# A change to a kernel

A Trainium2 kernel in raw Bass. Each change is traced through the code before it is run; then its result is given, and at the end why.

## The inputs

From the reference program:

~~~python
D_MODEL = 1024
BATCH = 1
SEQ = 256
DEPTH = 2
GRID_W = 64
CTX_LEN = 256
N_HEADS = 16
N_KV_HEADS = 4
HEAD_DIM = 64
GROUP = N_HEADS // N_KV_HEADS
ROPE_THETA = 10000.0
ROPE_PAIRS_PER_AXIS = HEAD_DIM // 4
Q_BLOCK = 128
D_CONV = D_MODEL
CONV_K = 31
CONV_PAD = (CONV_K - 1) // 2
D_FF = 2816
N_EXPERTS = 8
TOP_K = 2
D_EXPERT = 3584
MOE_BLOCK = 128
N_BRANCHES = 2
N_MOD = 6
EPS = 1e-6
Q_W = N_HEADS * HEAD_DIM
KV_W = N_KV_HEADS * HEAD_DIM
OFF_K = Q_W
OFF_V = OFF_K + KV_W
OFF_CONV = OFF_V + KV_W
OFF_GATE = OFF_CONV + 2 * D_CONV
IN_W = OFF_GATE + N_BRANCHES * D_MODEL
N_DENSE = (DEPTH + 1) // 2
N_MOE = DEPTH // 2
kernel_name = "hybrid_gqa_conformer_moe_dit"
_drawn_inputs = setup_inputs
def setup_inputs(seed: int = 0) -> dict:
    key = jax.random.key(seed)
    ks = iter(jax.random.split(key, 40))
    def nrm(shape, scale):
        return jax.random.normal(next(ks), shape, jnp.float32) * scale
    def gain(shape):
        return 1.0 + nrm(shape, 0.02)
    D = D_MODEL
    return {
        "x": nrm((BATCH, SEQ, D), 1.0),
        "c": nrm((BATCH, D), 1.0),
        "ctx": nrm((BATCH, CTX_LEN, D), 1.0),
        "c_ctx": nrm((D,), 1.0),
        "w_ada": nrm((DEPTH, D, N_MOD * D), D ** -0.5),
        "b_ada": nrm((DEPTH, N_MOD * D), 0.02),
        "g_mix": gain((DEPTH, D)),
        "g_ffn": gain((DEPTH, D)),
        "w_in": nrm((DEPTH, D, IN_W), D ** -0.5),
        "q_norm": gain((DEPTH, HEAD_DIM)),
        "k_norm": gain((DEPTH, HEAD_DIM)),
        "w_attn_o": nrm((DEPTH, Q_W, D), Q_W ** -0.5),
        "conv_dw": nrm((DEPTH, CONV_K, D_CONV), CONV_K ** -0.5),
        "conv_b": nrm((DEPTH, D_CONV), 0.02),
        "conv_ln_g": gain((DEPTH, D_CONV)),
        "conv_ln_b": nrm((DEPTH, D_CONV), 0.02),
        "w_conv_o": nrm((DEPTH, D_CONV, D), D_CONV ** -0.5),
        "w_out": nrm((DEPTH, D, D), D ** -0.5),
        "w_ff_gate": nrm((N_DENSE, D, D_FF), D ** -0.5),
        "w_ff_up": nrm((N_DENSE, D, D_FF), D ** -0.5),
        "w_ff_down": nrm((N_DENSE, D_FF, D), D_FF ** -0.5),
        "w_router": nrm((N_MOE, D, N_EXPERTS), D ** -0.5),
        "b_router": nrm((N_MOE, N_EXPERTS), 0.01),
        "w_moe_gate": nrm((N_MOE, N_EXPERTS, D, D_EXPERT), D ** -0.5),
        "w_moe_up": nrm((N_MOE, N_EXPERTS, D, D_EXPERT), D ** -0.5),
        "w_moe_down": nrm((N_MOE, N_EXPERTS, D_EXPERT, D), D_EXPERT ** -0.5),
        "g_final": gain((D,)),
    }
def setup_inputs(seed=0):
    import zlib
    import numpy as np
    out = dict(_drawn_inputs(seed))
    spreads = {}
    factors = {'q_norm': 8.0,
     'k_norm': 8.0,
     'conv_b': 6.684,
     'conv_ln_g': 2.709,
     'conv_ln_b': 3.606,
     'g_final': 7.786,
     'b_router': 3.212}
    for name, (base, spread) in spreads.items():
        noise = np.random.default_rng([zlib.crc32(name.encode()), seed]).standard_normal(out[name].shape)
        drawn = base * np.exp(spread * noise) if base else spread * noise
        out[name] = __import__('jax').numpy.asarray(drawn.astype(out[name].dtype))
    for name, factor in factors.items():
        out[name] = (out[name] * factor).astype(out[name].dtype)
    return out
~~~

## The kernel

This version passes the check below. Parts that the changes do not touch are left out, as marked.

~~~python
import concourse.bass as bass
from concourse import mybir
from contextlib import ExitStack, contextmanager
import numpy as np
P = 128
D = 1024
SEQ = 256
CTX = 256
TOK = SEQ + CTX
DEPTH = 2
NH, NKV, HD = 16, 4, 64
HALF = HD // 2
GRID_W = 64
ROPE_THETA = 10000.0
TAPS, PAD = 31, 15
DFF = 2816
NE = 8
DE = 3584
NMOD = 6
EPS = 1e-6
KT = D // P
QW, KVW = NH * HD, NKV * HD
OFF_K, OFF_V, OFF_CONV = QW, QW + KVW, QW + 2 * KVW
OFF_GATE = OFF_CONV + 2 * D
FT = DFF // P
CC = 256
CHUNK = KT * CC
HP = NH // 2
ZW = SEQ + 2 * PAD
EC = 512
NC = DE // EC
# ... lines 32 to 44 stand in the diff
        PHASES += [("ffn_up", _l, 2 * DFF // CC), ("ffn_down", _l, 2 * KT)]
BASE, COUNT, _n = {}, {}, 0
for _name, _l, _c in PHASES:
    BASE[_name, _l], COUNT[_name, _l] = _n, _c
# ... lines 49 to 51 left out
class Chain:
    def __init__(self, eng, sem):
        self.eng, self.sem, self.base, self.k = eng, sem, 0, 0
    def step(self, ins):
        self.k += 1
        ins.then_inc(self.sem, 1)
    def wait(self, back=0):
        self.eng.wait_ge(self.sem, self.base + (self.k - back))
    def link(self, ins):
        self.step(ins)
        self.wait()
    @contextmanager
    def loop(self, start, stop, count):
        at = self.base + self.k
# ... lines 66 to 69 left out
        self.base, self.k = at + (stop - start) * count, 0
def build(nc, A, out_t):
    f32, f32r, i32 = mybir.dt.float32, mybir.dt.float32r, mybir.dt.int32
    ALU, ACT, AX = mybir.AluOpType, mybir.ActivationFunctionType, mybir.AxisListType
    ds = bass.ds
    with ExitStack() as ctx:
        def sb(name, shape, dt=f32):
            return ctx.enter_context(nc.sbuf_tensor(name, shape, dt))
        def sem(name):
            return ctx.enter_context(nc.semaphore(name))
# ... lines 80 to 83 left out
        ident = sb("ident", [P, P])
        mean_w = sb("mean_w", [P, 1])
        ones = sb("ones", [P, P])
        rope = sb("rope", [P, 2, 2, HALF])
        dw = sb("dw", [P, DEPTH, KT, TAPS])
# ... lines 89 to 101 stand in the diff
        diag = sb("diag", [P, TOK // P, P])
        ss = sb("ss", [P, 4 * NH])
        nbias = sb("nbias", [P, 4])
        rowsum = sb("rowsum", [P, 4])
        rinv = sb("rinv", [P, 2])
        top = -(-nc.sbuf_base // 64) * 64
        end = nc.sbuf_usable_end
        def at(name, offset, shape, dt=f32):
            assert offset + 4 * int(np.prod(shape[1:])) <= end, (name, offset)
            return nc.alloc_sbuf_tensor_at(name, shape, dt, offset=offset)
        KB = 1024
        h_hi = at("h_hi", top, [P, KT, TOK], f32r)
        h_lo = at("h_lo", top + 16 * KB, [P, KT, TOK], f32r)
        r1 = top + 32 * KB
        r2 = r1 + 4 * KT * 2 * ZW
        r3, r4, r5, r6 = (r2 + n * 16 * KB for n in (1, 2, 3, 4))
        normed = at("normed", r1, [P, KT, TOK])
        zpad = at("zpad", r1, [P, KT, 2, ZW])
        conv_sq = at("conv_sq", r1, [P, KT, TOK])
        z_hi = at("z_hi", r1, [P, KT, TOK], f32r)
        conv = at("conv", r2, [P, KT, TOK])
# ... lines 123 to 136 left out
        prob_t = at("prob_t", r6 + 8 * KB, [P, 2, 4, P])
        k_dup = at("k_dup", r6 + 4 * KB, [P, 4, NKV, 2, HD])
        ff_normed = at("ff_normed", r1, [P, KT, TOK])
# ... lines 140 to 146 stand in the diff
        moe_raw = at("moe_raw", e0, [P, MOE_RAW - 2, CHUNK])
        e1 = e0 + 32 * KB
        t_hi = at("t_hi", e1, [P, 2, D], f32r)
# ... lines 150 to 167 left out
        before = at("before", e3 + 64 + KB, [P, P])
# ... lines 169 to 185 left out
        ps = ctx.enter_context(nc.psum_tensor("ps", [P, 8, 512], f32))
        raw_loaded = [sem(f"raw_loaded{s}") for s in range(MOE_RAW)]
        hi_done = sem("hi_done")
        lo_done = sem("lo_done")
# ... lines 190 to 198 stand in the diff
        turn_done, turn_copied = sem("turn_done"), sem("turn_copied")
# ... lines 200 to 207 stand in the diff
        gu_hi_done, gu_ready = sem("gu_hi_done"), sem("gu_ready")
        moe_consts, moe_fills = sem("moe_consts"), sem("moe_fills")
        wr_hi_done, wr_ready, tok_turned, tok_copied, logit_done = (sem(n) for n in ("wr_hi_done", "wr_ready", "tok_turned", "tok_copied", "logit_done"))
        top_ready, top_exp, mask_ready, pos_done, route_ready = (sem(n) for n in ("top_ready", "top_exp", "mask_ready", "pos_done", "route_ready"))
        pick_ready, pick_g_ready, sent, xe_hi_done, xe_lo_done = (sem(n) for n in ("pick_ready", "pick_g_ready", "sent", "xe_hi_done", "xe_lo_done"))
        silu_done, hid_done, hid_turned, hu_hi_done, hu_lo_done = (sem(n) for n in ("silu_done", "hid_done", "hid_turned", "hu_hi_done", "hu_lo_done"))
        y_zeroed, y_copied, put_turned, put_copied, back_done, back_added = (sem(n) for n in ("y_zeroed", "y_copied", "put_turned", "put_copied", "back_done", "back_added"))
# ... lines 215 to 218 left out
        def src(name, l, i, s):
            def cols(w, c):
                return w.rearrange("(t p) c -> p t c", p=P)[:, :, ds(c, CC)]
            if name in ("ag_a", "ag_b"):
                first = OFF_CONV + (D // 2 if name == "ag_b" else 0)
                return cols(A["w_in"][l], i * CC + (first + D if s == 0 else first))
# ... lines 225 to 231 stand in the diff
                return cols(A["w_ff_up" if s else "w_ff_gate"][l // 2], i * CC)
            half = FT // 2
            w = A["w_ff_down"][l // 2].rearrange("(t p) c -> p t c", p=P)
            return w[:, s * half:(s + 1) * half, ds(i * P, P)]
        def as_chunk(name, buf):
# ... lines 237 to 242 stand in the diff
            a = slot_ % MOE_PARTS
            return (w_hi[:, a, :], w_lo[:, a, :]) if a < 2 else (w_hi_3[:], w_lo_3[:])
# ... lines 245 to 254 left out
        def step(l, u):
            nt = tokens(l) // P
            t = u % nt
            return u // nt, t, (range(4) if t < SEQ // P else range(2, 4))
        block = ctx.enter_context(nc.Block())
        @block.sync
        def _(sp):
            sp.dma_start(cvec[:, :, :], A["c_t"]).then_inc(c_loaded, 16)
            def load(name, l, i, wait=True):
                n = BASE[name, l] + 2 * i
                for s in range(2):
# ... lines 266 to 281 stand in the diff
            w_g, w_u, w_d = (A[n].rearrange("l e (t p) c -> (l e) p t c", p=P) for n in ("w_moe_gate", "w_moe_up", "w_moe_down"))
            def moe_load(e, q, j, slot_, w, row, rows, col, cols):
                sp.wait_ge(lo_done, q * MOE_N + (j + (DENSE_CHUNKS - MOE_RAW + 1)))
# ... lines 285 to 313 left out
        def _(pool):
            nc.gpsimd.memset(mean_w[:], 1.0 / D).then_inc(fills, 1)
            nc.gpsimd.memset(eps_t[:], EPS).then_inc(fills, 1)
            nc.gpsimd.memset(ones[:], 1.0).then_inc(fills, 1)
# ... lines 318 to 325 stand in the diff
                    act.wait_ge(mm_done, n - 1)
                nc.scalar.activation(w_hi[:, s, :], raw[:, s, :], ACT.Copy).then_inc(hi_done, 1)
            def phase(name, l, evacuate, start=0, stop=None):
                n0, pairs = BASE[name, l], COUNT[name, l] // 2
                stop = pairs if stop is None else stop
                last = (name, l) == LAST_PHASE and stop == pairs
                def body(i, more=True):
                    n = n0 + 2 * i
                    split(n + 1, 1, n0 // 2 + i, first=isinstance(n, int) and n == 0)
# ... lines 335 to 340 stand in the diff
                    start += 1
                if stop - last > start:
                    with act.Fori(start, stop - last) as i:
                        body(i)
                if last:
                    body(stop - 1, more=False)
            def none(i, n, s):
# ... lines 348 to 356 stand in the diff
                for k in range(KT):
                    act.wait_ge(unit_done, nrm * KT + k + 1)
# ... lines 359 to 365 stand in the diff
                for s in range(2):
                    act.wait_ge(evac[s], (BASE[name, l] + COUNT[name, l]) // 2)
# ... lines 368 to 386 stand in the diff
                    for b in range(nt // 2):
                        ins = nc.scalar.activation(q_tm[:, 2 * b:2 * b + 2, ds(i * (2 * CC) + s * CC, CC)],
                                                   ps[:, 2 * s + b, :].rearrange("p (t c) -> p t c", t=2), ACT.Copy)
                    ins.then_inc(evac[s], 1)
# ... lines 391 to 396 left out
                def e_ag(name):
                    def run(i, n, s):
# ... lines 399 to 448 left out
                def e_ga(i, n, s):
                    act.wait_ge(mm_done, n + 1)
                    act.wait_ge(sig_used, i * 2 + (4 * l + s) + 1)
                    nc.scalar.activation(sig[:, :, 0:T], ps[:, 2 * s:2 * s + 2, 0:T], ACT.Sigmoid).then_inc(evac[s], 1)
                def e_gc(i, n, s):
                    act.wait_ge(mm_done, n + 1)
                    nc.scalar.activation(gate_c[:, ds(i * 4 + 2 * s, 2), 0:T], ps[:, 2 * s:2 * s + 2, 0:T], ACT.Sigmoid).then_inc(evac[s], 1)
# ... lines 456 to 463 stand in the diff
                for k in range(KT):
                    act.wait_ge(cunit_done, l * KT + k + 1)
                    own.link(nc.scalar.activation(conv[:, k, 0:T], conv[:, k, 0:T], ACT.Silu,
                                                  bias=vecs[:, 4, l, k:k + 1], scale=vecs[:, 3, l, k:k + 1]))
                    nc.scalar.activation(z_hi[:, k, 0:T], conv[:, k, 0:T], ACT.Copy).then_inc(z_hi_done, 1)
                def e_co(i, n, s):
                    act.wait_ge(merged_done, i * 2 + (4 * l + s + 1) + 1)
                    nc.scalar.activation(m_hi[:, ds(i * 4 + 2 * s, 2), 0:T], merged[:, ds(i * 4 + 2 * s, 2), 0:T], ACT.Copy).then_inc(m_hi_done, 1)
# ... lines 472 to 488 stand in the diff
            nc.scalar.activation(wr_hi[:], wr[:], ACT.Copy).then_inc(wr_hi_done, 1)
            for g in range(8):
# ... lines 491 to 551 left out
            with act.Fori(0, FULL) as f:
# ... lines 553 to 556 left out
                    expert(f + NE, v)
                    copy_rows(v + 1, f * MOE_N + ((NE + 1) * MOE_N + DENSE_CHUNKS))
# ... lines 559 to 572 stand in the diff
                V.tensor_tensor(w_lo[:, s, :], raw[:, s, :], w_hi[:, s, :].bitcast(f32), ALU.subtract).then_inc(lo_done, 1)
            def phase(name, l, evacuate, start=0, stop=None, between=None, count=0):
                n0, pairs = BASE[name, l], COUNT[name, l] // 2
                stop = pairs if stop is None else stop
                last = (name, l) == LAST_PHASE and stop == pairs
                by = 2 if name == "ffn_down" else 1
                def body(i, more=True):
                    for b in range(by):
                        n = n0 + 2 * by * i + 2 * b
                        split(n + 1, 1)
                        evacuate(i * by + b, n, 0, b)
                        if between:
                            between(i, 0)
# ... lines 586 to 591 stand in the diff
                    with own.loop(start, stop // by - last, count) as i:
                        body(i)
                if last:
# ... lines 595 to 611 stand in the diff
                for k in range(KT + 2):
                    if k < KT:
                        V.tensor_tensor(buf[:, k, 0:T], x[:, k, 0:T], ps[:, 5, 0:T], ALU.mult).then_inc(unit_done, 1)
                    if k >= 2:
                        b = k - 2
                        dve.wait_ge(h_hi_done, nrm * KT + b + 1)
                        V.tensor_tensor(h_lo[:, b, 0:T], buf[:, b, 0:T], h_hi[:, b, 0:T].bitcast(f32), ALU.subtract).then_inc(h_ready, 1)
            for l in range(DEPTH):
# ... lines 620 to 629 stand in the diff
                    V.memset(zpad[:, :, g, 0:PAD], 0.0)
                    own.step(V.memset(zpad[:, :, g, PAD + SEQ:ZW], 0.0))
                def e_ag(name):
                    def run(i, n, s, b):
# ... lines 634 to 707 left out
                with own.loop(0, HP // 2, 2 * U + TAPS_ATT * S) as r:
# ... lines 709 to 719 left out
                    for w in range(2 * U):
# ... lines 721 to 729 left out
                        done = upto
# ... lines 731 to 740 left out
                def e_co(i, n, s, b):
# ... lines 742 to 748 left out
                    V.tensor_tensor(m_lo[:, ds(i * 4 + 2 * s, 2), 0:T], m, m_hi[:, ds(i * 4 + 2 * s, 2), 0:T].bitcast(f32), ALU.subtract).then_inc(m_ready, 1)
                def add_to_x(which, k, bank):
# ... lines 751 to 757 stand in the diff
                    for a in range(2):
                        ins = add_to_x(2, i * 4 + (2 * s + a), 2 * s + a)
                    ins.then_inc(evac[s], 1)
# ... lines 761 to 764 left out
                    taps(i * 2 + s, TAPS_AO, TAPS)
                    taps(i * 2 + (s + KT // 2), TAPS_AO2, TAPS)
# ... lines 767 to 779 stand in the diff
                for k in range(KT + 2):
                    if k < KT:
                        V.tensor_tensor(conv[:, k, 0:T], conv[:, k, 0:T], ps[:, 7, 0:T], ALU.mult).then_inc(cunit_done, 1)
# ... lines 783 to 789 left out
                if l % 2 == 0:
                    def e_up(i, n, s, b):
# ... lines 792 to 801 stand in the diff
                            add_to_x(5, i, 2 * b).then_inc(evac[b], 2)
                    phase("ffn_up", l, e_up)
# ... lines 804 to 872 left out
            def add_back(v):
                dve.wait_ge(back_added, v * 4 + 1)
                for a in range(4):
                    dve.wait_ge(back_done, v * 4 + (a + 1) + 1)
# ... lines 877 to 883 stand in the diff
                h = q * NC
                moe_split(n, 0, 0)
# ... lines 886 to 915 left out
            with dve.Fori(0, FULL) as f:
# ... lines 917 to 923 left out
                    add_back(v + 1)
# ... lines 925 to 930 stand in the diff
                V.scalar_tensor_tensor(out=x[:, k, 0:SEQ], in0=x[:, k, 0:SEQ], scalar=g_final[:, k:k + 1], in1=ps[:, 5, 0:SEQ],
                                       op0=ALU.mult, op1=ALU.mult).then_inc(out_ready, 1)
        @block.tensor
        def _(pe):
            mm = nc.tensor.matmul
# ... lines 936 to 944 left out
            def by_feature(xh, xl, T):
                def run(i, n, s, hi, lo, block_ready=None):
# ... lines 947 to 955 left out
            def by_token(tiles):
                def run(i, n, s, hi, lo, block_ready=None):
                    for t in range(tiles):
                        r = slice(t * P, (t + 1) * P)
                        out = ps[:, 2 * s + t // 2, t % 2 * CC:(t % 2 + 1) * CC]
                        for k in range(KT):
                            ins = three(out, [(h_hi[:, k, r], hi[:, k, :]), (h_hi[:, k, r], lo[:, k, :]), (h_lo[:, k, r], hi[:, k, :])],
# ... lines 963 to 969 stand in the diff
                    n = n0 + 2 * i
# ... lines 971 to 990 stand in the diff
                mm(ps[:, bank, 0:T], ones[:], diag[:, 0:T // P, :].rearrange("p t c -> p (t c)"), start=True, stop=True).then_inc(done, 1)
            def waits(sem_, base, blocks=1):
# ... lines 993 to 1026 stand in the diff
                        pe.wait_ge(turn_copied, tg - 1)
                    for b in range(4):
# ... lines 1029 to 1055 left out
                def weigh(g):
                    hp, u = divmod(g, U)
                    h2, t, keys = step(l, u)
                    kv = (2 * hp + h2) * NKV // NH
# ... lines 1060 to 1074 left out
                    if g % (2 * U) == 2 * U - 1:
                        weigh(g)
# ... lines 1077 to 1098 stand in the diff
                            pe.wait_ge(evac[b], ii * 2 + n0 // 2)
                            for s in range(2):
                                pe.wait_ge(lo_done, ii * 4 + (n0 + 2 * b + s + 1))
                                hi, lo = as_chunk("ffn_down", w_hi[:, s, :]), as_chunk("ffn_down", w_lo[:, s, :])
# ... lines 1103 to 1214 left out
            with pe.Fori(0, FULL) as f:
                used = pe.value_load(full_i[0:1, 1, ds(f, 1)], min_val=0, max_val=1)
                with pe.If(used > 0):
                    v = f * 2 + (NE + 1)
                    send(v)
                    expert(f + NE, v)
# ... lines 1221 to 1228 stand in the diff
    from concourse.bass_utils import run_bass_kernel_spmd as run
    a = {k: np.asarray(v) for k, v in inputs.items()}
    def c(v):
        return np.ascontiguousarray(v)
    def blocks(v):
        return c(np.moveaxis(v.reshape(*v.shape[:-1], -1, P), -1, 0))
# ... lines 1235 to 1237 left out
    rope = np.stack([np.cos(ang), np.sin(ang)]).astype(np.float32).reshape(2, SEQ // P, P, HALF).transpose(2, 0, 1, 3)
    arrays = {
        "x_t": c(a["x"][0].T), "ctx_t": c(a["ctx"][0].T),
        "c_t": c(np.stack([a["c"][0], a["c_ctx"]], -1).reshape(KT, P, 2).transpose(1, 0, 2)),
        "ident": np.eye(P, dtype=np.float32), "rope": c(rope),
        "dw": c(a["conv_dw"].transpose(0, 2, 1).reshape(DEPTH, KT, P, TAPS).transpose(2, 0, 1, 3)),
# ... lines 1244 to 1251 stand in the diff
        "before": np.triu(np.ones((P, P), np.float32), 1),
        "rank8": c(np.broadcast_to(np.arange(NE, 0, -1, dtype=np.float32), (P, NE))),
# ... lines 1254 to 1257 left out
    A = {k: nc.dram_tensor("in_" + k, v.shape, mybir.dt.from_np(v.dtype), kind="ExternalInput").ap() for k, v in arrays.items()}
# ... lines 1259 to 1262 left out
~~~

## The check

Each version is built for the chip and then run in the instruction-level simulator with its race detector on. The run must end, and the outputs must be finite and agree with the reference within bounds. A version can fail by a data race, a semaphore race, a deadlock, NaN or inf, wrong values, a read of memory that it has not written, or a refusal by the build. The simulator fills memory that was never written with NaN and refuses most reads of bytes that still belong to an earlier tile.

## Change 1, to the kernel above

~~~diff
--- before.py
+++ after.py
@@ -32,13 +32,16 @@
 TAPS_Q, TAPS_KV, TAPS_ATT = 8, 12, 24
 TAPS_AO = (TAPS_KV + TAPS) // 2
 TAPS_AO2 = (TAPS_ATT + TAPS) // 2
+ADA = NMOD * D // CC
+ADA_PHASES = {"ag_a": 0, "q": 2, "kv": 4, "ag_b": 5, "attn_o": 7, "ga": 9, "gc": 11}
+ADA_FIRST = ADA - 13
 MOE_RAW = 6
 MOE_N = 6 * NC
 MOE_PARTS = 3
 FULL = 2 * SEQ // (P + 1)
 PHASES = []
 for _l in range(DEPTH):
-    PHASES += [("ada", _l, NMOD * D // CC), ("ag_a", _l, D // CC), ("q", _l, QW // CC), ("kv", _l, 2), ("ag_b", _l, D // CC),
+    PHASES += [("ag_a", _l, D // CC), ("q", _l, QW // CC), ("kv", _l, 2), ("ag_b", _l, D // CC),
                ("attn_o", _l, D // CC), ("ga", _l, D // CC), ("gc", _l, D // CC), ("conv_o", _l, D // CC),
                ("w_out", _l, D // CC)]
     if _l % 2 == 0:
@@ -89,13 +92,11 @@
         vecs = sb("vecs", [P, 5, DEPTH, KT])
         g_final = sb("g_final", [P, KT])
         qk_gain = sb("qk_gain", [P, 2, DEPTH, HD])
-        b_ada = sb("b_ada", [P, DEPTH, NMOD * KT])
+        b_ada = sb("b_ada", [P, DEPTH * NMOD * KT])
         cvec = sb("cvec", [P, KT, 2])
         cs = sb("cs", [P, KT, 2])
-        cs_split = sb("cs_split", [P, KT, 4], f32r)
-        pair_sum = sb("pair_sum", [4, 2])
-        ada_row = sb("ada_row", [4, 2, CC])
-        mods = sb("mods", [P, NMOD * KT, 2])
+        ada_row_0 = sb("ada_row_0", [2, CC])
+        mods = sb("mods", [P, DEPTH * NMOD * KT, 2])
         scale1 = sb("scale1", [P, KT, 2])
         eps_t = sb("eps_t", [P, 1])
         col = sb("col", [P, TOK // P])
@@ -140,7 +141,10 @@
         gu_hi = at("gu_hi", r1, [P, FT, TOK], f32r)
         gu_lo = at("gu_lo", r1 + FT * 2 * KB, [P, FT, TOK], f32r)
         ff_silu = at("ff_silu", r1 + FT * 4 * KB, [P, 2, TOK])
-        ff_gu = at("ff_gu", r1 + FT * 4 * KB + 4 * KB, [P, 2, TOK])
+        ada_raw = at("ada_raw", r1 + 94 * KB, [P, CHUNK])
+        ada_row_1 = at("ada_row_1", r4, [2, CC])
+        ada_row = (ada_row_0, ada_row_1)
+        ada_first = at("ada_first", r3, [P, 2, CHUNK])
         w_hi_3 = at("w_hi_3", top, [P, CHUNK], f32r)
         w_lo_3 = at("w_lo_3", top + 16 * KB, [P, CHUNK], f32r)
         e0 = r1 + 16 * KB
@@ -190,9 +194,10 @@
         mm_done = sem("mm_done")
         evac = [sem("evac0"), sem("evac1")]
         c_loaded, consts_loaded, x_loaded, fills = (sem(n) for n in ("c_loaded", "consts_loaded", "x_loaded", "fills"))
-        cs_done, cs_hi_done, cs_ready = (sem(n) for n in ("cs_done", "cs_hi_done", "cs_ready"))
-        ada_turned, scale_ready = sem("ada_turned"), sem("scale_ready")
-        sq_done, ms_done, std_done = (sem(n) for n in ("sq_done", "ms_done", "std_done"))
+        cs_done = sem("cs_done")
+        ada_first_loaded = [sem("ada_first_loaded0"), sem("ada_first_loaded1")]
+        ada_loaded, ada_done, ada_copied, ada_turned, mods_done = (sem(n) for n in ("ada_loaded", "ada_done", "ada_copied", "ada_turned", "mods_done"))
+        sq_done, sum_done, ms_done, std_done = (sem(n) for n in ("sq_done", "sum_done", "ms_done", "std_done"))
         diag_done, spread_done = sem("diag_done"), sem("spread_done")
         unit_done, h_hi_done, h_ready = (sem(n) for n in ("unit_done", "h_hi_done", "h_ready"))
         qk_sq, qk_ss, qk_std, qk_ready = (sem(n) for n in ("qk_sq", "qk_ss", "qk_std", "qk_ready"))
@@ -200,8 +205,8 @@
         score_done, nbias_done, exp_done, prob_done = (sem(n) for n in ("score_done", "nbias_done", "exp_done", "prob_done"))
         pt_done, pt_copied, pv_done = (sem(n) for n in ("pt_done", "pt_copied", "pv_done"))
         o_hi_done, o_lo_done = sem("o_hi_done"), sem("o_lo_done")
-        conv_done, mean_done, mean_diag, mean_spread, cent_done, csq_done, var_done = (
-            sem(n) for n in ("conv_done", "mean_done", "mean_diag", "mean_spread", "cent_done", "csq_done", "var_done"))
+        csum_done, csum_spread, cent_done, csq_done, csq_sum, var_done = (
+            sem(n) for n in ("csum_done", "csum_spread", "cent_done", "csq_done", "csq_sum", "var_done"))
         cstd_done, var_diag, var_spread = (sem(n) for n in ("cstd_done", "var_diag", "var_spread"))
         cunit_done, z_hi_done, z_ready = (sem(n) for n in ("cunit_done", "z_hi_done", "z_ready"))
         sig_used, merged_done, m_hi_done, m_ready = (sem(n) for n in ("sig_used", "merged_done", "m_hi_done", "m_ready"))
@@ -225,7 +230,7 @@
             first = {"q": 0, "kv": OFF_K, "ga": OFF_GATE, "gc": OFF_GATE + D}
             if name in first:
                 return cols(A["w_in"][l], i * (2 * CC) + (first[name] + s * CC))
-            square = {"ada": "w_ada", "attn_o": "w_attn_o", "conv_o": "w_conv_o", "w_out": "w_out"}
+            square = {"attn_o": "w_attn_o", "conv_o": "w_conv_o", "w_out": "w_out"}
             if name in square:
                 return cols(A[square[name]][l], i * (2 * CC) + s * CC)
             if name == "ffn_up":
@@ -237,6 +242,10 @@
             if name == "ffn_down":
                 return buf[:, 0:FT // 2 * P].rearrange("p (t c) -> p t c", c=P)
             return buf.rearrange("p (t c) -> p t c", c=CC)
+        def ada_number(name, l, i):
+            if name in ADA_PHASES:
+                return i + (l * ADA + ADA_FIRST + ADA_PHASES[name])
+            return i + (l + 1) * ADA if name == "ffn_up" else None
         def moe_slot(slot_):
             return raw[:, slot_, :] if slot_ < 2 else moe_raw[:, slot_ - 2, :]
         def moe_parts(slot_):
@@ -266,16 +275,36 @@
                     if wait:
                         sp.wait_ge(lo_done, n + (s - 1))
                     sp.dma_start(as_chunk(name, raw[:, s, :]), src(name, l, i, s)).then_inc(raw_loaded[s], 16)
+            def ada_load(l, jl, dst, loaded):
+                w = A["w_ada"][l].rearrange("(t p) c -> p t c", p=P)
+                sp.dma_start(dst.rearrange("p (t c) -> p t c", c=CC), w[:, :, ds(jl * CC, CC)]).then_inc(loaded, 16)
+            def load_beside(name, l, i):
+                j = ada_number(name, l, i)
+                if j is not None:
+                    sp.wait_ge(ada_done, j)
+                    if name == "ffn_up":
+                        ada_load(l + 1, i, ada_raw[:], ada_loaded)
+                    else:
+                        ada_load(l, i + (ADA_FIRST + ADA_PHASES[name]), ada_raw[:], ada_loaded)
             for name, l, chunks in PHASES:
                 if BASE[name, l] == 0:
-                    load(name, l, 0, wait=False)
-                    for dst, nm in ((ident, "ident"), (rope, "rope"), (dw, "dw"), (vecs, "vecs"), (g_final, "g_final"),
-                                    (qk_gain, "qk_gain"), (b_ada, "b_ada"), (pair_sum, "pair_sum")):
-                        sp.dma_start(dst[:], A[nm]).then_inc(consts_loaded, 16)
-                    sp.dma_start(x[:, :, 0:SEQ], A["x_t"].rearrange("(k p) t -> p k t", p=P)).then_inc(x_loaded, 16)
-                    sp.dma_start(x[:, :, SEQ:TOK], A["ctx_t"].rearrange("(k p) t -> p k t", p=P)).then_inc(x_loaded, 16)
+                    for j in range(ADA_FIRST):
+                        if j >= 2:
+                            sp.wait_ge(ada_done, j - 1)
+                        ada_load(0, j, ada_first[:, j % 2, :], ada_first_loaded[j % 2])
+                        if j == ADA_FIRST - 3:
+                            load(name, l, 0, wait=False)
+                        if j != 1:
+                            continue
+                        for dst, nm in ((ident, "ident"), (rope, "rope"), (dw, "dw"), (vecs, "vecs"), (g_final, "g_final"),
+                                        (qk_gain, "qk_gain"), (b_ada, "b_ada")):
+                            sp.dma_start(dst[:], A[nm]).then_inc(consts_loaded, 16)
+                        sp.dma_start(x[:, :, 0:SEQ], A["x_t"].rearrange("(k p) t -> p k t", p=P)).then_inc(x_loaded, 16)
+                        sp.dma_start(x[:, :, SEQ:TOK], A["ctx_t"].rearrange("(k p) t -> p k t", p=P)).then_inc(x_loaded, 16)
+                    load_beside(name, l, 0)
                 with sp.Fori(1 if BASE[name, l] == 0 else 0, chunks // 2) as i:
                     load(name, l, i)
+                    load_beside(name, l, i)
             sp.wait_ge(mm_done, DENSE_CHUNKS)
             for dst, nm in ((wr, "w_router"), (b_router, "b_router"), (iota, "iota"), (before, "before"), (rank8, "rank8")):
                 sp.dma_start(dst[:], A[nm]).then_inc(moe_consts, 16)
@@ -318,8 +347,7 @@
         @block.scalar
         def _(act):
             own = Chain(act, act_own)
-            for s_ in (gu_hi_done, put_copied):
-                act.nop().then_inc(s_, 1)
+            act.nop().then_inc(put_copied, 1)
             def split(n, s, pair, first=False):
                 act.wait_ge(raw_loaded[s], pair * 16 + 16)
                 if not first:
@@ -335,6 +363,9 @@
                     evacuate(i, n, 0)
                     if more:
                         split(n + 2, 0, n0 // 2 + 1 + i)
+                    j = ada_number(name, l, i)
+                    if j is not None:
+                        ada_copy(j)
                     evacuate(i, n + 1, 1)
                 if n0 == 0:
                     body(start)
@@ -348,9 +379,12 @@
                 pass
             act.wait_ge(c_loaded, 16)
             nc.scalar.activation(cs[:], cvec[:], ACT.Silu).then_inc(cs_done, 1)
-            act.wait_ge(cs_done, 1)
-            nc.scalar.activation(cs_split[:, :, 0:2], cs[:], ACT.Copy).then_inc(cs_hi_done, 1)
-            split(0, 0, 0, first=True)
+            def ada_copy(j, b=0):
+                act.wait_ge(ada_done, j + 1)
+                nc.scalar.activation(ada_row[b][:], ps[0:2, 4 + b, 0:CC], ACT.Copy).then_inc(ada_copied, 1)
+            def squares(dst, src_, T, done):
+                for k in range(KT):
+                    nc.scalar.activation(dst[:, k, 0:T], src_[:, k, 0:T], ACT.Square).then_inc(done, 1)
             def norm(nrm, l, T, shift, buf):
                 act.wait_ge(ms_done, nrm + 1)
                 nc.scalar.activation(col[:, 0:T // P], ps[:, 5, 0:T // P], ACT.Sqrt, bias=eps_t[:, 0:1]).then_inc(std_done, 1)
@@ -359,7 +393,7 @@
                     for g in range(T // SEQ):
                         seg_ = slice(g * SEQ, (g + 1) * SEQ)
                         own.step(nc.scalar.activation(buf[:, k, seg_], buf[:, k, seg_], ACT.Identity,
-                                                      bias=mods[:, shift * KT + k, g:g + 1], scale=scale1[:, k, g:g + 1]))
+                                                      bias=mods[:, (l * NMOD + shift) * KT + k, g:g + 1], scale=scale1[:, k, g:g + 1]))
                     own.wait()
                     nc.scalar.activation(h_hi[:, k, 0:T], buf[:, k, 0:T], ACT.Copy).then_inc(h_hi_done, 1)
             def whole(name, l):
@@ -368,19 +402,18 @@
             for l in range(DEPTH):
                 T = tokens(l)
                 nt = T // P
-                def e_ada(i, n, s):
-                    act.wait_ge(mm_done, n + 1)
-                    a = i * 2 + (s - 1 + l * COUNT["ada", l])
-                    if not (l == 0 and isinstance(i, int) and i == 0):
-                        act.wait_ge(ada_turned, a)
-                    nc.scalar.activation(ada_row[:, s, :], ps[0:4, 2 * s, 0:CC], ACT.Copy).then_inc(evac[s], 1)
                 if l == 0:
+                    for j in range(ADA_FIRST // 2):
+                        ada_copy(j, j % 2)
                     act.wait_ge(x_loaded, 32)
                     act.wait_ge(fills, 3)
                 else:
-                    whole(*PHASES[[p[:2] for p in PHASES].index(("ada", l)) - 1][:2])
-                nc.scalar.activation(normed[:], x[:], ACT.Square).then_inc(sq_done, 1)
-                phase("ada", l, e_ada)
+                    whole(*PHASES[[p[:2] for p in PHASES].index(("ag_a", l)) - 1][:2])
+                squares(normed, x, TOK, sq_done)
+                if l == 0:
+                    for j in range(ADA_FIRST // 2, ADA_FIRST):
+                        ada_copy(j, j % 2)
+                    split(0, 0, 0, first=True)
                 norm(2 * l, l, TOK, 0, normed)
                 def e_q(i, n, s):
                     act.wait_ge(mm_done, n + 1)
@@ -456,8 +489,9 @@
                 phase("attn_o", l, none)
                 phase("ga", l, e_ga)
                 phase("gc", l, e_gc, 0, 1)
-                act.wait_ge(cent_done, l + 1)
-                nc.scalar.activation(conv_sq[:, :, 0:T], conv[:, :, 0:T], ACT.Square).then_inc(csq_done, 1)
+                for k in range(KT):
+                    act.wait_ge(cent_done, l * KT + k + 1)
+                    nc.scalar.activation(conv_sq[:, k, 0:T], conv[:, k, 0:T], ACT.Square).then_inc(csq_done, 1)
                 phase("gc", l, e_gc, 1, 2)
                 act.wait_ge(var_done, l + 1)
                 nc.scalar.activation(col[:, 0:nt], ps[:, 7, 0:nt], ACT.Sqrt, bias=eps_t[:, 0:1]).then_inc(cstd_done, 1)
@@ -472,17 +506,17 @@
                 phase("conv_o", l, e_co)
                 phase("w_out", l, none)
                 whole("w_out", l)
-                nc.scalar.activation(ff_normed[:, :, 0:T], x[:, :, 0:T], ACT.Square).then_inc(sq_done, 1)
+                squares(ff_normed, x, T, sq_done)
                 norm(2 * l + 1, l, T, 3, ff_normed)
                 if l % 2 == 0:
                     def e_up(i, n, s):
                         act.wait_ge(mm_done, n + 1)
                         if s == 0:
-                            act.wait_ge(evac[1], i + BASE["ffn_up", l] // 2)
+                            act.wait_ge(gu_ready, i + 1)
                             nc.scalar.activation(ff_silu[:], ps[:, 0:2, :], ACT.Silu).then_inc(evac[0], 1)
                         else:
                             act.wait_ge(evac[1], i + (BASE["ffn_up", l] // 2 + 1))
-                            nc.scalar.activation(gu_hi[:, ds(i * 2, 2), :], ff_gu[:], ACT.Copy).then_inc(gu_hi_done, 1)
+                            nc.scalar.activation(gu_hi[:, ds(i * 2, 2), :], ff_silu[:], ACT.Copy).then_inc(gu_hi_done, 1)
                     phase("ffn_up", l, e_up)
                     phase("ffn_down", l, none)
             act.wait_ge(moe_consts, 16 * 5)
@@ -559,14 +593,14 @@
                 with act.Else():
                     act.nop()
             act.wait_ge(x_final, 1)
-            nc.scalar.activation(ff_normed[:, :, 0:SEQ], x[:, :, 0:SEQ], ACT.Square).then_inc(sq_done, 1)
+            squares(ff_normed, x, SEQ, sq_done)
             act.wait_ge(ms_done, 2 * DEPTH + 1)
             nc.scalar.activation(col[:, 0:SEQ // P], ps[:, 5, 0:SEQ // P], ACT.Sqrt, bias=eps_t[:, 0:1]).then_inc(std_done, 1)
         @block.vector
         def _(dve):
             own = Chain(dve, dve_own)
             V = nc.vector
-            for s_ in (sig_used, merged_done, hid_done, back_added):
+            for s_ in (sig_used, merged_done, gu_ready, hid_done, back_added):
                 dve.nop().then_inc(s_, 1)
             def split(n, s):
                 dve.wait_ge(hi_done, n + 1)
@@ -586,6 +620,9 @@
                         if more:
                             split(n + 2, 0)
                         evacuate(i * by + b, n + 1, 1, b)
+                        j = ada_number(name, l, i)
+                        if j is not None:
+                            ada_add(j)
                         if between:
                             between(i, 1)
                 if stop // by - last > start:
@@ -595,17 +632,35 @@
                     body(stop - 1, more=False)
             def none(i, n, s, b):
                 pass
-            dve.wait_ge(cs_hi_done, 1)
-            V.tensor_tensor(cs_split[:, :, 2:4], cs[:], cs_split[:, :, 0:2].bitcast(f32), ALU.subtract).then_inc(cs_ready, 1)
-            split(0, 0)
-            dve.wait_ge(consts_loaded, 8 * 16)
+            dve.wait_ge(consts_loaded, 7 * 16)
+            def ada_add(j):
+                dve.wait_ge(ada_turned, j + 1)
+                V.tensor_tensor(mods[:, ds(j * 2, 2), :], ps[:, 6, 0:4].rearrange("p (t c) -> p t c", c=2),
+                                b_ada[:, ds(j * 2, 2)].unsqueeze(2).to_broadcast([P, 2, 2]), ALU.add).then_inc(mods_done, 1)
+            acc = diag.rearrange("p t c -> p (t c)")
+            def sum_blocks(buf, T, ready, base, done):
+                for k in range(1, KT):
+                    if ready:
+                        dve.wait_ge(ready, base + k + 1)
+                    if k > 1:
+                        own.wait()
+                    own.step(V.tensor_tensor(acc[:, 0:T], buf[:, 0, 0:T] if k == 1 else acc[:, 0:T], buf[:, k, 0:T], ALU.add))
+                own.wait()
+                V.memset(rinv[:], 0.0).then_inc(done, 1)
             def make_diag(done, value, T):
                 dve.wait_ge(done, value)
                 own.link(V.reciprocal(col[:, 0:T // P], col[:, 0:T // P]))
                 return V.tensor_tensor(diag[:, 0:T // P, :], ident[:].unsqueeze(1).to_broadcast([P, T // P, P]),
                                        col[:, 0:T // P].unsqueeze(2).to_broadcast([P, T // P, P]), ALU.mult)
             def norm(nrm, l, T, which, scale, buf):
-                own.step(V.scalar_tensor_tensor(out=scale1[:], in0=mods[:, scale * KT:(scale + 1) * KT, :], scalar=1.0,
+                sum_blocks(buf, T, sq_done, nrm * KT, sum_done)
+                if nrm == 0:
+                    for j in range(ADA_FIRST // 2, ADA_FIRST):
+                        ada_add(j)
+                    split(0, 0)
+                row = (l * NMOD + scale) * KT
+                dve.wait_ge(mods_done, l * ADA + (ADA_FIRST if scale == 1 else ADA))
+                own.step(V.scalar_tensor_tensor(out=scale1[:], in0=mods[:, row:row + KT, :], scalar=1.0,
                                                 in1=vecs[:, which, l, :].unsqueeze(2).to_broadcast([P, KT, 2]), op0=ALU.add, op1=ALU.mult))
                 make_diag(std_done, nrm + 1, T).then_inc(diag_done, 1)
                 dve.wait_ge(spread_done, nrm + 1)
@@ -620,10 +675,9 @@
                 T = tokens(l)
                 nt = T // P
                 S = T // SEQ
-                phase("ada", l, none)
-                dve.wait_ge(ada_turned, (l + 1) * COUNT["ada", l])
-                own.link(V.tensor_tensor(mods[:], ps[:, 4, 0:2 * NMOD * KT].rearrange("p (t c) -> p t c", c=2),
-                                         b_ada[:, l, :].unsqueeze(2).to_broadcast([P, NMOD * KT, 2]), ALU.add))
+                if l == 0:
+                    for j in range(ADA_FIRST // 2):
+                        ada_add(j)
                 norm(2 * l, l, TOK, 0, 1, normed)
                 dve.wait_ge(h_ready, (2 * l + 1) * KT)
                 for g in range(S):
@@ -751,7 +805,7 @@
                     for g in range(S):
                         xs = x[:, ds(k, 1), g * SEQ:(g + 1) * SEQ]
                         ins = V.scalar_tensor_tensor(out=xs, in0=ps[:, bank:bank + 1, g * SEQ:(g + 1) * SEQ],
-                                                     scalar=mods[:, ds(k + which * KT, 1), g], in1=xs, op0=ALU.mult, op1=ALU.add)
+                                                     scalar=mods[:, ds(k + (l * NMOD + which) * KT, 1), g], in1=xs, op0=ALU.mult, op1=ALU.add)
                     return ins
                 def e_out(i, n, s, b):
                     dve.wait_ge(mm_done, n + 1)
@@ -767,13 +821,13 @@
                 phase("attn_o", l, e_ao, between=taps_ao, count=2 * (TAPS_AO - TAPS_KV + TAPS_AO2 - TAPS_ATT) * S)
                 phase("ga", l, e_ga, between=taps_ga, count=2 * (TAPS - TAPS_AO + TAPS - TAPS_AO2) * S)
                 own.wait()
-                V.memset(rinv[:], 0.0).then_inc(conv_done, 1)
-                dve.wait_ge(mean_done, l + 1)
-                V.tensor_tensor(diag[:, 0:nt, :], ident[:].unsqueeze(1).to_broadcast([P, nt, P]),
-                                ps[:, 6, 0:nt].unsqueeze(2).to_broadcast([P, nt, P]), ALU.mult).then_inc(mean_diag, 1)
+                sum_blocks(conv, T, None, 0, csum_done)
                 phase("gc", l, none, 0, 1)
-                dve.wait_ge(mean_spread, l + 1)
-                V.tensor_tensor(conv[:, :, 0:T], conv[:, :, 0:T], ps[:, 6, 0:T].unsqueeze(1).to_broadcast([P, KT, T]), ALU.subtract).then_inc(cent_done, 1)
+                dve.wait_ge(csum_spread, l + 1)
+                for k in range(KT):
+                    V.scalar_tensor_tensor(out=conv[:, k, 0:T], in0=ps[:, 5, 0:T], scalar=-1.0 / D, in1=conv[:, k, 0:T],
+                                           op0=ALU.mult, op1=ALU.add).then_inc(cent_done, 1)
+                sum_blocks(conv_sq, T, csq_done, l * KT, csq_sum)
                 phase("gc", l, none, 1, 2)
                 make_diag(cstd_done, l + 1, T).then_inc(var_diag, 1)
                 dve.wait_ge(var_spread, l + 1)
@@ -792,10 +846,9 @@
                         if s == 1:
                             dve.wait_ge(mm_done, n + 1)
                             dve.wait_ge(evac[0], i + (BASE["ffn_up", l] // 2 + 1))
+                            V.tensor_tensor(ff_silu[:], ps[:, 2:4, :], ff_silu[:], ALU.mult).then_inc(evac[1], 1)
                             dve.wait_ge(gu_hi_done, i + 1)
-                            V.tensor_tensor(ff_gu[:], ps[:, 2:4, :], ff_silu[:], ALU.mult).then_inc(evac[1], 1)
-                            dve.wait_ge(gu_hi_done, i + 1 + 1)
-                            V.tensor_tensor(gu_lo[:, ds(i * 2, 2), :], ff_gu[:], gu_hi[:, ds(i * 2, 2), :].bitcast(f32), ALU.subtract).then_inc(gu_ready, 1)
+                            V.tensor_tensor(gu_lo[:, ds(i * 2, 2), :], ff_silu[:], gu_hi[:, ds(i * 2, 2), :].bitcast(f32), ALU.subtract).then_inc(gu_ready, 1)
                     def e_down(i, n, s, b):
                         if s == 1:
                             dve.wait_ge(mm_done, n + 1)
@@ -877,7 +930,7 @@
                     for b in range(2):
                         k = 2 * a + b
                         ins = V.scalar_tensor_tensor(out=x[:, k, 0:SEQ], in0=ps[:, 2 + a, b * SEQ:(b + 1) * SEQ],
-                                                     scalar=mods[:, 5 * KT + k, 0:1], in1=x[:, k, 0:SEQ], op0=ALU.mult, op1=ALU.add)
+                                                     scalar=mods[:, ((DEPTH - 1) * NMOD + 5) * KT + k, 0:1], in1=x[:, k, 0:SEQ], op0=ALU.mult, op1=ALU.add)
                     ins.then_inc(back_added, 1)
             def expert(e, e_next, q, v, row0):
                 n = q * MOE_N + DENSE_CHUNKS
@@ -925,6 +978,7 @@
                 with dve.Else():
                     dve.nop()
             V.memset(full_e[:], 0.0).then_inc(x_final, 1)
+            sum_blocks(ff_normed, SEQ, sq_done, 2 * DEPTH * KT, sum_done)
             make_diag(std_done, 2 * DEPTH + 1, SEQ).then_inc(diag_done, 1)
             dve.wait_ge(spread_done, 2 * DEPTH + 1)
             for k in range(KT):
@@ -963,7 +1017,7 @@
                                         k == 0, k == KT - 1)
                     return ins
                 return run
-            def phase(name, l, run, start_=0, stop=None, after=None, block_ready=None):
+            def phase(name, l, run, start_=0, stop=None, block_ready=None):
                 n0, pairs = BASE[name, l], COUNT[name, l] // 2
                 stop = pairs if stop is None else stop
                 def body(i, **first):
@@ -971,20 +1025,19 @@
                     for s in range(2):
                         start(n + s, s, i + n0 // 2)
                         run(i, n + s, s, as_chunk(name, w_hi[:, s, :]), as_chunk(name, w_lo[:, s, :]), **first).then_inc(mm_done, 1)
-                    if after:
-                        after(i, n)
-                if n0 == 0:
-                    body(0)
-                    start_ = 1
+                        j = ada_number(name, l, i)
+                        if j is not None:
+                            (ada_turn if s else ada)(j)
                 if block_ready:
                     body(start_, block_ready=block_ready)
                     start_ += 1
-                with pe.Fori(start_, stop) as i:
-                    body(i)
-            def mean(buf, T, bank, done):
+                if stop > start_:
+                    with pe.Fori(start_, stop) as i:
+                        body(i)
+            def mean(summed, value, T, bank, done):
+                pe.wait_ge(summed, value)
                 for t in range(T // P):
-                    for k in range(KT):
-                        ins = mm(ps[:, bank, t:t + 1], buf[:, k, t * P:(t + 1) * P], mean_w[:], start=k == 0, stop=k == KT - 1)
+                    ins = mm(ps[:, bank, t:t + 1], diag[:, t, :], mean_w[:], start=True, stop=True)
                 ins.then_inc(done, 1)
             def spread(made, value, T, bank, done):
                 pe.wait_ge(made, value)
@@ -993,34 +1046,41 @@
                 def block_ready(k):
                     pe.wait_ge(sem_, base + k // blocks + 1)
                 return block_ready
-            pe.wait_ge(cs_ready, 1)
-            pe.wait_ge(consts_loaded, 8 * 16)
+            def ada(j, first=False):
+                raw_ = (ada_first[:, j % 2, :] if first else ada_raw[:]).rearrange("p (t c) -> p t c", c=CC)
+                if first:
+                    pe.wait_ge(ada_first_loaded[j % 2], j // 2 * 16 + 16)
+                else:
+                    pe.wait_ge(ada_loaded, (j - ADA_FIRST) * 16 + 16)
+                for k in range(KT):
+                    ins = mm(ps[0:2, 4 + (j % 2 if first else 0), 0:CC], cs[:, k, :], raw_[:, k, :], start=k == 0, stop=k == KT - 1)
+                ins.then_inc(ada_done, 1)
+            def ada_turn(j, b=0):
+                pe.wait_ge(ada_copied, j + 1)
+                pe.wait_ge(mods_done, j)
+                for a in range(2):
+                    ins = mm(ps[:, 6, 2 * a:2 * a + 2], ada_row[b][:, a * P:(a + 1) * P], ident[0:2, 0:2], start=True, stop=True)
+                ins.then_inc(ada_turned, 1)
+            pe.wait_ge(cs_done, 1)
+            for j in range(ADA_FIRST):
+                ada(j, first=True)
+                if j == 1:
+                    pe.wait_ge(consts_loaded, 7 * 16)
+                if j:
+                    ada_turn(j - 1, (j - 1) % 2)
+            ada_turn(ADA_FIRST - 1, (ADA_FIRST - 1) % 2)
             pe.wait_ge(fills, 3)
             for l in range(DEPTH):
                 T = tokens(l)
                 nt = T // P
-                pe.wait_ge(sq_done, 2 * l + 1)
-                mean(normed, TOK, 5, ms_done)
-                def ada(i, n, s, hi, lo):
-                    out = ps[0:4, 2 * s, 0:CC]
-                    for k in range(KT):
-                        mm(out, cs_split[:, k, :], hi[:, k, :], start=k == 0, stop=k == KT - 1)
-                    for k in range(KT):
-                        ins = mm(ps[0:2, 2 * s, 0:CC], cs_split[:, k, 0:2], lo[:, k, :], start=False, stop=k == KT - 1, skip_group_check=True)
-                    return ins
-                def ada_turn(i, n):
-                    for s in range(2):
-                        pe.wait_ge(evac[s], i + (BASE["ada", l] // 2 + 1))
-                        for a in range(2):
-                            ins = mm(ps[:, 4, ds(i * 8 + (4 * s + 2 * a), 2)], ada_row[:, s, a * P:(a + 1) * P], pair_sum[:], start=True, stop=True)
-                        ins.then_inc(ada_turned, 1)
-                phase("ada", l, ada, after=ada_turn)
+                mean(sum_done, 2 * l + 1, TOK, 5, ms_done)
                 spread(diag_done, 2 * l + 1, TOK, 5, spread_done)
                 phase("ag_a", l, by_feature(h_hi, h_lo, T), block_ready=waits(h_ready, 2 * l * KT))
                 phase("q", l, by_token(nt))
                 phase("kv", l, by_token(TOK // P))
                 phase("ag_b", l, by_feature(h_hi, h_lo, T))
                 pe.wait_ge(qk_ready, 4 * l + 4)
+                pe.wait_ge(mods_done, ada_number("ag_b", l, 1) + 1)
                 for g, (kind, t, a) in enumerate(turn_groups(l)):
                     tg = turn_base(l) + g
                     if tg >= 2:
@@ -1077,22 +1137,18 @@
                 pe.wait_ge(o_lo_done, (l + 1) * HP)
                 phase("attn_o", l, by_feature(o_hi, o_lo, T))
                 phase("ga", l, by_feature(h_hi, h_lo, T))
-                pe.wait_ge(conv_done, l + 1)
-                mean(conv, T, 6, mean_done)
-                spread(mean_diag, l + 1, T, 6, mean_spread)
+                spread(csum_done, l + 1, T, 5, csum_spread)
                 phase("gc", l, by_feature(h_hi, h_lo, T), 0, 1)
-                pe.wait_ge(csq_done, l + 1)
-                mean(conv_sq, T, 7, var_done)
                 phase("gc", l, by_feature(h_hi, h_lo, T), 1, 2)
+                mean(csq_sum, l + 1, T, 7, var_done)
                 spread(var_diag, l + 1, T, 7, var_spread)
                 phase("conv_o", l, by_feature(z_hi, z_lo, T), block_ready=waits(z_ready, l * KT))
                 phase("w_out", l, by_feature(m_hi, m_lo, T), block_ready=waits(m_ready, l * KT // 2, 2))
-                pe.wait_ge(sq_done, 2 * l + 2)
-                mean(ff_normed, T, 5, ms_done)
+                mean(sum_done, 2 * l + 2, T, 5, ms_done)
                 spread(diag_done, 2 * l + 2, T, 5, spread_done)
                 if l % 2 == 0:
                     phase("ffn_up", l, by_feature(h_hi, h_lo, T), block_ready=waits(h_ready, (2 * l + 1) * KT))
-                    pe.wait_ge(gu_ready, COUNT["ffn_up", l] // 2)
+                    pe.wait_ge(gu_ready, COUNT["ffn_up", l] // 2 + 1)
                     n0 = BASE["ffn_down", l]
                     with pe.Fori(0, KT // 2) as ii:
                         for b in range(2):
@@ -1221,8 +1277,7 @@
                     last_rows(f + (NE + 1), v + 1)
                 with pe.Else():
                     pe.nop()
-            pe.wait_ge(sq_done, 2 * DEPTH + 1)
-            mean(ff_normed, SEQ, 5, ms_done)
+            mean(sum_done, 2 * DEPTH + 1, SEQ, 5, ms_done)
             spread(diag_done, 2 * DEPTH + 1, SEQ, 5, spread_done)
 def kernel(**inputs):
     import concourse.bacc as bacc
@@ -1244,8 +1299,7 @@
         "vecs": blocks(np.stack([a[n] for n in ("g_mix", "g_ffn", "conv_b", "conv_ln_g", "conv_ln_b")])),
         "g_final": blocks(a["g_final"]),
         "qk_gain": c(np.broadcast_to(np.stack([a["q_norm"], a["k_norm"]])[None], (P, 2, DEPTH, HD))),
-        "b_ada": blocks(a["b_ada"]),
-        "pair_sum": np.concatenate([np.eye(2, dtype=np.float32)] * 2),
+        "b_ada": c(blocks(a["b_ada"]).reshape(P, -1)),
         "w_router": c(a["w_router"][0].reshape(KT, P, NE).transpose(1, 0, 2)),
         "b_router": c(np.broadcast_to(a["b_router"], (P, NE))),
         "iota": c(np.broadcast_to(np.arange(2 * P, dtype=np.float32), (P, 2 * P))),
~~~

### Trace

1. Diff inventory, in order:
   - Constants: `ADA` = 6·1024/256 = 24, `ADA_FIRST` = 11, and the "ada" phase leaves `PHASES`.
   - SBUF names: `b_ada` is flattened, `cs_split` and `pair_sum` go, and `ada_row_0` and a two-layer `mods` appear. `ff_gu` goes. `ada_raw`, `ada_row_1` and `ada_first` are placed by offset.
   - Semaphores: the `ada_*`, `mods_done`, `sum_done` and `csum_*`/`csq_sum` families replace older ones.
   - SP: `ada_first` loads, then `load_beside`.
   - ACT: `ada_copy`, `squares` per block, and in-place `ff_silu`.
   - DVE: `ada_add`, `sum_blocks`, and centring by `scalar_tensor_tensor`.
   - PE: `ada` in bank 4 (also 5 at the start), `ada_turn` in bank 6, `mean` from `diag`, and the centring spread in bank 5.
   - Host: `b_ada` reshaped.

2. Numbering. The pairs are ag_a 2, q 2, kv 1, ag_b 2, attn_o 2, ga 2, gc 2, which make 13. Layer 0 gives j = 11..23. `ffn_up` has 22 chunks, so 11 pairs, j = 24..34, loaded from `w_ada[1]` chunks 0..10. Layer 1 gives 24+11 = 35..47. There is no gap or repeat. `mods[:, ds(j * 2, 2)]` reaches 94..95 of 96. The host array becomes [128, 2·48], the same order.

3. Space. Named small tensors from `ident` to `rinv` add to 9632 bytes: 3524 through `dw`, 5284 through `b_ada`, 7204 through `mods`, 9336 through `diag`. Lines 80 to 83 are left out; if they hold `x`, `raw`, `w_hi` and `w_lo` at 16 KiB each, the stack is 75168 bytes and `top` is 75200, assuming base 0. `ada_raw` ends at `r1 + 102 KB`, so 75200 + 137216 = 212416. Usable space is 224−16, about 208 KiB, or about 212,800. It fits by about 400 bytes, and padding the tiny tensors to 32 bytes costs about 128. The margin is thin but positive.

4. Overlaps. r2 = r1+18304, so r3 = r1+33.875 KiB, r4 = 49.875 and r6 = 81.875. `k_dup` is 8 KiB at r6+4 and ends at 93.875. `prob_t` ends there too. `ff_silu` covers 88..92. `ada_raw` covers 94..102. Could a 16 KiB tensor at r6 (to 97.875) meet it? Lines 123 to 136 are left out, so that remains open. Among the printed placements nothing overlaps while live; the MoE loads start after `sp.wait_ge(mm_done, DENSE_CHUNKS)`.

5. Start, SP against PE. Chunks 0 and 1 go to the two `ada_first` slots. Chunk 2 waits `ada_done` ≥ 1, so chunk 0 has been read. PE waits `j // 2 * 16 + 16` on a semaphore per slot, which is one transfer in flight each. The constants are seven transfers, waited as `7 * 16` before `ada_turn(0)` reads `ident`. `cs` is waited through `cs_done`.

6. Start, banks and rows. ada(2) reuses bank 4; it follows `ada_turn(0)`, which waited `ada_copied` ≥ 1. Copy 2 rewrites `ada_row[0]`; its `ada_done` ≥ 3 comes after turn 0 in the matmul stream, and the Trainium skill (TensorE page) states that matmuls complete in program order. Turn j waits `mods_done` ≥ j before rewriting bank 6. Mean in bank 5 follows turn 9, hence copy 9. `ada_row_1` is last read by turn 9, before any ag_a result exists.

7. Could the start hang? ACT copies 0..4, squares x, then copies 5..10. `x` is issued at j == 1, before any SP wait. DVE adds 0..4, sums the squares, then adds 5..10. PE stalls at turn 5 until ACT returns, and ACT needs only `x_loaded` and `fills`. `raw` pair 0 is issued at j = 8 after `ada_done` ≥ 7. ACT's `split(0, 0, 0)` comes after copy 10. No cycle.

8. Steady pair. PE runs chunk n, `ada(j)`, chunk n+1, `ada_turn(j)`. ACT does `split(n + 2, 0)`, `ada_copy(j)`, evacuate. The split needs SP's load of pair i+1, which sits behind load_beside(i) with `ada_done` ≥ j, met by the previous pair. PE's turn needs copy j and the DVE's add j−1 only. At the last pair the next phase's first chunk is loaded the same way. The value (j−11)·16+16 counts one transfer at a time, since load j waits for ada(j−1). The chain advances.

9. Attention boundary. Turn groups may touch bank 6; `pe.wait_ge(mods_done, ada_number("ag_b", l, 1) + 1)` is 18 for layer 0, exactly adds 0..17. Bank 4 was freed by `ada_copied`. Back in attn_o, PE first waits `o_lo_done`. The attention reads themselves are largely left out.

10. `sum_blocks`. For k = 1 it writes `acc` (the bytes of `diag`) with no own wait. Is PE still reading them? The prior spread was waited by `spread_done`, `csum_spread` or `var_spread`. Each later add has `own.wait()`, which the same-engine read after write needs. `sq_done` bases are nrm·8, the last 32. `make_diag` waits std or cstd, which follows the mean that reads `diag`.

11. Means. `diag[:, t, :]` times 1/1024 sums the features into token partitions. The ones matrix gives the sum in every partition, and `scalar=-1.0 / D` turns it into minus the mean. Only one tensor input is in PSUM, so the operands are legal. Each `conv` block reaches ACT through `cent_done`, and `csq_done` orders later rewrites.

12. gc order. PE moves the variance mean after pair 1. DVE makes `csq_sum` before that pair, and ACT squares between the pairs. PE's pair 1 needs DVE splits, DVE needs ACT's squares, and ACT needs `cent_done`, which waits on a spread before pair 0. No cycle.

13. `ff_silu` in place. Silu at pair i waits `gu_ready` ≥ i+1: the nop gives 1 for pair 0, and pair 10 needs 11, which is ten results plus the nop. DVE multiplies and raises `evac[1]`; ACT copies and raises `gu_hi_done` to i+1; DVE subtracts and raises `gu_ready`. PE waits 11+1 = 12. The removed `gu_hi_done` nop matches the new wait.

14. `mods` readers. Norms wait 11, 24, 35, 48. Scale rows 8..15 and shift rows 0..7 come from chunks 0..7. The gate of w_out needs chunk 11 of its layer; DVE's add of chunk 12 waited on a turn that had waited `mods_done` ≥ 12, so it is ordered. `add_back` reads rows 88..95, covered by 48.

15. Weighing. No printed line leads to a failure. The riskiest new access is the DMA into `ada_raw`; its reuse is closed by `sp.wait_ge(ada_done, j)`. What stays open is an unseen tensor above r1+94 KiB and the thin space margin. The forecast is a pass.

Verdict before the run: it passes the check (chance of passing: 80 in 100).

### Result

The version passed the check.

## Why change 1 passed

A near version failed with a semaphore race:

~~~text
SemaphoreRace: PE (I-9433) waits for semaphore $116 ada_loaded >= 16, which can be met by SP (I-119) (incremented it to 16) and also by SP (I-120) (incremented it to 32): on hardware the wait may pass after either.
~~~

From that version to this one (the hunks that bear on the fault; 5 others are left out):

~~~diff
--- before.py
+++ after.py
@@ -194,4 +196,5 @@
         c_loaded, consts_loaded, x_loaded, fills = (sem(n) for n in ("c_loaded", "consts_loaded", "x_loaded", "fills"))
         cs_done = sem("cs_done")
+        ada_first_loaded = [sem("ada_first_loaded0"), sem("ada_first_loaded1")]
         ada_loaded, ada_done, ada_copied, ada_turned, mods_done = (sem(n) for n in ("ada_loaded", "ada_done", "ada_copied", "ada_turned", "mods_done"))
         sq_done, sum_done, ms_done, std_done = (sem(n) for n in ("sq_done", "sum_done", "ms_done", "std_done"))
@@ -273,7 +276,7 @@
                         sp.wait_ge(lo_done, n + (s - 1))
                     sp.dma_start(as_chunk(name, raw[:, s, :]), src(name, l, i, s)).then_inc(raw_loaded[s], 16)
-            def ada_load(l, jl, dst):
+            def ada_load(l, jl, dst, loaded):
                 w = A["w_ada"][l].rearrange("(t p) c -> p t c", p=P)
-                sp.dma_start(dst.rearrange("p (t c) -> p t c", c=CC), w[:, :, ds(jl * CC, CC)]).then_inc(ada_loaded, 16)
+                sp.dma_start(dst.rearrange("p (t c) -> p t c", c=CC), w[:, :, ds(jl * CC, CC)]).then_inc(loaded, 16)
             def load_beside(name, l, i):
                 j = ada_number(name, l, i)
@@ -281,7 +284,7 @@
                     sp.wait_ge(ada_done, j)
                     if name == "ffn_up":
-                        ada_load(l + 1, i, ada_raw[:])
+                        ada_load(l + 1, i, ada_raw[:], ada_loaded)
                     else:
-                        ada_load(l, i + (ADA_FIRST + ADA_PHASES[name]), ada_raw[:])
+                        ada_load(l, i + (ADA_FIRST + ADA_PHASES[name]), ada_raw[:], ada_loaded)
             for name, l, chunks in PHASES:
                 if BASE[name, l] == 0:
@@ -289,5 +292,5 @@
                         if j >= 2:
                             sp.wait_ge(ada_done, j - 1)
-                        ada_load(0, j, ada_first[:, j % 2, :])
+                        ada_load(0, j, ada_first[:, j % 2, :], ada_first_loaded[j % 2])
                         if j == ADA_FIRST - 3:
                             load(name, l, 0, wait=False)
@@ -1044,22 +1047,27 @@
                     pe.wait_ge(sem_, base + k // blocks + 1)
                 return block_ready
-            def ada(j, raw_=None):
-                raw_ = (ada_raw[:] if raw_ is None else raw_).rearrange("p (t c) -> p t c", c=CC)
-                pe.wait_ge(ada_loaded, j * 16 + 16)
+            def ada(j, first=False):
+                raw_ = (ada_first[:, j % 2, :] if first else ada_raw[:]).rearrange("p (t c) -> p t c", c=CC)
+                if first:
+                    pe.wait_ge(ada_first_loaded[j % 2], j // 2 * 16 + 16)
+                else:
+                    pe.wait_ge(ada_loaded, (j - ADA_FIRST) * 16 + 16)
                 for k in range(KT):
-                    ins = mm(ps[0:2, 4, 0:CC], cs[:, k, :], raw_[:, k, :], start=k == 0, stop=k == KT - 1)
+                    ins = mm(ps[0:2, 4 + (j % 2 if first else 0), 0:CC], cs[:, k, :], raw_[:, k, :], start=k == 0, stop=k == KT - 1)
                 ins.then_inc(ada_done, 1)
-            def ada_turn(j):
+            def ada_turn(j, b=0):
                 pe.wait_ge(ada_copied, j + 1)
                 pe.wait_ge(mods_done, j)
                 for a in range(2):
-                    ins = mm(ps[:, 6, 2 * a:2 * a + 2], ada_row[:, a * P:(a + 1) * P], ident[0:2, 0:2], start=True, stop=True)
+                    ins = mm(ps[:, 6, 2 * a:2 * a + 2], ada_row[b][:, a * P:(a + 1) * P], ident[0:2, 0:2], start=True, stop=True)
                 ins.then_inc(ada_turned, 1)
             pe.wait_ge(cs_done, 1)
             for j in range(ADA_FIRST):
+                ada(j, first=True)
                 if j == 1:
                     pe.wait_ge(consts_loaded, 7 * 16)
-                ada(j, ada_first[:, j % 2, :])
-                ada_turn(j)
+                if j:
+                    ada_turn(j - 1, (j - 1) % 2)
+            ada_turn(ADA_FIRST - 1, (ADA_FIRST - 1) % 2)
             pe.wait_ge(fills, 3)
             for l in range(DEPTH):
~~~

The easiest place to break is the start. SP issues `w_ada` chunks 0 and 1 back to back, because `if j >= 2:` guards only later ones, so two transfers are in flight at once. In the near version both incremented `ada_loaded`, and PE waited `pe.wait_ge(ada_loaded, j * 16 + 16)`. The message names that pair: PE (I-9433) waits for 16, which SP (I-119) or SP (I-120) can meet. From chunk 2 on, `sp.wait_ge(ada_done, j - 1)` still lets load j overlap load j−1, so the fault was not confined to the first wait (the message names only that one).

This version gives each slot its own semaphore, `ada_first_loaded[j % 2]`, waited as `j // 2 * 16 + 16`. Load j into a slot waits until `ada(j-2)` has finished, so each semaphore has one transfer in flight. `ada_loaded` now serves only chunks from 11 on. There `sp.wait_ge(ada_done, j)` holds load j until chunk j−1 is consumed, so `(j - ADA_FIRST) * 16 + 16` has one meaning.

The rule is in the message and in the Trainium skill's DMA page: two DMAs in flight sharing a semaphore can satisfy a wait before the earlier has landed, hence one semaphore per in-flight slot. Of the other edits between the two versions, two `ada_row` buffers and banks 4 and 5 let PE run `ada(j)` ahead of `ada_turn(j - 1)`, and the new order puts the `consts_loaded` wait before `ada_turn(0)`, which reads `ident`; the message does not concern them.

On a chip. No chip run of this version is shown, and a pass in the simulator leaves that open.

The trace in hindsight. The forecast was right. Step 5 decided it: "PE waits `j // 2 * 16 + 16` on a semaphore per slot, which is one transfer in flight each"; step 8 closed the steady loads the same way. Step 15 ranked `ada_raw` as the riskiest access, whereas the near version broke at `ada_first`, already closed in step 5. Steps 3 and 4 rested on left-out lines 80 to 83 and 123 to 136, and step 9 on left-out attention code. The pass settles that the build found space and that the simulator saw no clash above `r1 + 94 KB`.

To carry over. When a preload loop issues its first DMAs without a wait between them, count how many can be in flight on each semaphore, and check that every increment that a consumer's wait does not count is ordered after that wait or after the increments that it counts; a semaphore per buffer slot with a reuse wait gives that.
